# A change to a kernel

A Trainium2 kernel in raw Bass. Each change is traced through the code before it is run; then its result is given, and at the end why.

## The inputs

From the reference program:

~~~python
D_MODEL = 1024
BATCH = 1
SEQ = 512
DEPTH = 2
GRID_W = 64
CTX_LEN = 256
N_MIXERS = 2
N_ATT = (DEPTH + 1) // 2
N_RWKV = DEPTH // 2
HEAD_DIM = 64
ATT_Q_HEADS = D_MODEL // HEAD_DIM
ATT_KV_HEADS = ATT_Q_HEADS // 4
ATT_GROUP = ATT_Q_HEADS // ATT_KV_HEADS
WINDOW = 128
BLOCK = 128
ROPE_BASE = 10000.0
RWKV_HEADS = D_MODEL // HEAD_DIM
DECAY_LORA = 64
ICLR_LORA = 64
GATE_LORA = 128
D_FF = 4 * D_MODEL
NORM_EPS = 1e-6
GN_EPS = 64e-5
NEG_INF = -1e30
F32 = jnp.float32
PLE_DIM = 256
N_EVEN = (DEPTH + 1) // 2
N_ODD = DEPTH // 2
DA_HEADS = 4
DA_HEAD_DIM = 64
DA_V_DIM = 2 * DA_HEAD_DIM
DA_QK_WIDTH = DA_HEADS * 2 * DA_HEAD_DIM
DA_WIDTH = DA_HEADS * DA_V_DIM
HG_HEADS = 4
HG_KDIM = 128
HG_VDIM = 128
HG_KWIDTH = HG_HEADS * HG_KDIM
HG_WIDTH = HG_HEADS * HG_VDIM
HG_CHUNK = 64
DL_HEADS = 16
DL_HEAD_DIM = D_MODEL // DL_HEADS
DL_PAIRS = ((128, 1), (512, 4), (2048, 16))
FFN_DIM = 4 * D_MODEL
ROPE_THETA = 500000.0
ROT_DIM = 64 // 4
ALPHA = (2 * DEPTH) ** 0.25
def setup_inputs(seed=0):
    out = dict(first_inputs(seed))
    for name, value in second_inputs(seed + 1).items():
        if name != "x":
            out[name + "_2"] = value
    return out
def setup_inputs(seed=0):
    import zlib
    import numpy as np
    out = dict(_drawn_inputs(seed))
    spreads = {}
    factors = {'ada_b': 2.792,
     'att_q_gain': 8.0,
     'att_k_gain': 8.0,
     'att_sink': 8.0,
     'rwkv_w1': 5.484,
     'rwkv_w2': 5.829,
     'rwkv_gn_g': 3.213,
     'rwkv_gn_b': 46.947,
     'da_lambda_2': 5.601,
     'da_subln_g_2': 64.0,
     'hg_lb_logits_2': 26.859,
     'hg_norm_g_2': 64.0,
     'ple_norm_g_2': 4.297,
     'ln1_g_2': 4.101,
     'ln1_b_2': 4.279,
     'ln2_g_2': 4.182,
     'ln2_b_2': 4.528}
    for name, (base, spread) in spreads.items():
        noise = np.random.default_rng([zlib.crc32(name.encode()), seed]).standard_normal(out[name].shape)
        drawn = base * np.exp(spread * noise) if base else spread * noise
        out[name] = jnp.asarray(drawn.astype(out[name].dtype))
    for name, factor in factors.items():
        out[name] = (out[name] * factor).astype(out[name].dtype)
    return out
~~~

## The kernel

This version passes the check below. Parts that the changes do not touch are left out, as marked.

~~~python
from contextlib import ExitStack
import math
import numpy as np
import concourse.bass as bass
from concourse import mybir
P = 128
F32 = mybir.dt.float32
F32R = mybir.dt.float32r
ALU = mybir.AluOpType
ACT = mybir.ActivationFunctionType
AX = mybir.AxisListType
MUL, ADD, SUB, MAX, MIN = ALU.mult, ALU.add, ALU.subtract, ALU.max, ALU.min
T = 512
TC = 256
TT = T + TC
CH = 64
# ... lines 17 to 24 left out
    at = 0
# ... lines 26 to 36 left out
class Sig:
# ... lines 38 to 40 left out
    def up(self, *key, by=1):
        self.n += by
        assert not self.final or self.value[key] == self.n, (self.name, key)
        self.value[key] = self.n
        return self.sem, by
    def at(self, *key):
        assert not self.final or key in self.value, (self.name, key)
        return self.sem, self.value.get(key, 1)
    def all(self):
        return self.sem, max(self.value.values(), default=1)
    def now(self):
# ... lines 52 to 69 left out
        for kind, q in MLP_STEPS:
# ... lines 71 to 96 left out
def _units():
    out, of_panel, held = [], {}, {}
    started = {}
    for p, (_, stage, kc) in enumerate(PANELS):
# ... lines 101 to 103 left out
        nb = 2 if stage in ("feat", "odd") else 3
# ... lines 105 to 112 left out
def program(nc, ins, out_d, scratch):
    ctx = ExitStack()
    uid = [0]
    def alloc(stack, shape, dt=F32, name="t"):
        uid[0] += 1
        return stack.enter_context(nc.sbuf_tensor(f"{name}{uid[0]}", shape, dt))
    sigs = []
    def sig(name):
        sigs.append(Sig(ctx, nc, name))
        return sigs[-1]
    def after(e, *done):
        for s in done:
            e.wait_ge(*s.all())
    B = [ctx.enter_context(nc.psum_tensor(f"ps{i}", [P, 512], F32)) for i in range(8)]
    CST = alloc(ctx, [P, 5, P], name="cst")
# ... lines 128 to 137 left out
    ID, ONES, BONES = CST[:, 0, :], CST[:, 1, :], CST[:, 2, :]
# ... lines 139 to 147 left out
    BOTH = [MAIN, CTX]
# ... lines 149 to 170 left out
        p, kc, m, _, held, _ = UNITS[u]
# ... lines 172 to 178 left out
        p, kc, m, _, _, _ = UNITS[u]
# ... lines 180 to 282 left out
        def __init__(self, name, st, src, hi, lo, segs, layer, which, banks, order, room=None):
# ... lines 284 to 373 left out
    AUNITS = []
# ... lines 375 to 387 left out
        o, n, _ = BOTH[s]
# ... lines 389 to 584 left out
    NSM = alloc(st2, [P, 3, 4, 8], name="nsm")
# ... lines 586 to 595 left out
    def att_pe(e):
# ... lines 597 to 610 left out
        def out(n):
# ... lines 612 to 614 left out
            nb = len(blocks)
# ... lines 616 to 644 left out
    def att_act(e):
# ... lines 646 to 655 left out
        def soft(n):
            nb, s, sm = len(AUNITS[n][2]), S4[n % 3], NSM[:, n % 3, :, :]
# ... lines 658 to 703 left out
    def att_dve(e):
# ... lines 705 to 717 left out
        def maxima(n):
            g, q0, blocks, nw, mask = AUNITS[n]
            nb, s, sm = len(blocks), S4[n % 3], NSM[:, n % 3, :, :]
# ... lines 721 to 729 left out
        def soft(n):
            g, nb, s, sm = AUNITS[n][0], len(AUNITS[n][2]), S4[n % 3], NSM[:, n % 3, :, :]
# ... lines 732 to 768 left out
        def __init__(self, u0, mm, ac, dv, src, segs, add, tail, then, ready=None):
# ... lines 770 to 829 left out
    class Mlp:
        def __init__(self, stage, src, segs, st, HH, HL, gate, alpha, tick, norm, tail=None, then=(), bank_read=None):
# ... lines 832 to 855 left out
        def key(self, t):
            kind, q, m, s, u, f = self.tiles[t]
            return ("unit", u) if s == len(self.segs) - 1 else ("tile", t)
        def free(self, e, t):
            if t >= 0:
                kind, f = self.tiles[t][0], self.tiles[t][5]
# ... lines 862 to 978 left out
    def mlp0_dve(e):
        for i in range(18):
            n1.dve_step(e, i)
            if i == 1:
                dve_lo(e, mlp0.u0 + 1)
# ... lines 984 to 990 stand in the diff
    XX = alloc(stF, [P, 8, TT], name="xx")
    XMH, XML = alloc(stF, [P, 8, TT], F32R, "xmh"), alloc(stF, [P, 8, TT], F32R, "xml")
    BS = alloc(stF, [P, 8, T], name="bs")
    st3 = ExitStack()
    RS = alloc(st3, [P, TT], name="rs")
    st3.close()
    SCN = alloc(stF, [P, T], name="scn")
    MX = [alloc(stF, [P, TT], name="mx") for _ in range(2)]
    LR = [alloc(stF, [P, TT], name="lr"), alloc(stF, [64, TT], name="lr")]
# ... lines 1000 to 1005 stand in the diff
    XSAVE, ATS = scratch["xs"], scratch["at"]
    fn_ac, fn_dv = sig("fnorm_act"), sig("fnorm_dve")
    ft_mm, ft_ac, ft_dv = sig("feat_mm"), sig("feat_act"), sig("feat_dve")
    scn_in, x_out = sig("scn_in"), sig("x_saved")
    tm_out = [sig(f"tile{i}_stored") for i in range(12)]
    ft_po = sig("feat_pool")
# ... lines 1012 to 1017 stand in the diff
    MIXES = [(1, BOTH, 1, 0), (4, BOTH, 1, 1), (5, [MAIN], 2, 2), (0, [MAIN], 8, 4), (2, BOTH, 8, 12), (3, BOTH, 8, 20)]
    DECAYS = [(d, m, sg) for m in range(8) for sg in BOTH for d in range(2)]
    KV = [(m, s) for m in range(8) for s in range(2)]
    def fe_dst(idx, m, sg):
        o, n, _ = sg
        return FE[o // CH:(o + n) // CH, :, idx, m, :].rearrange("c p t -> p c t")
# ... lines 1024 to 1031 left out
    def alone(e, s):
        if s.n:
            e.wait_ge(*s.now())
    def feat_pe(e):
# ... lines 1036 to 1038 left out
        def tile(g, i, s):
            t = FT_ORDER.index((g, i, s))
            mu, segs, nu, u0 = MIXES[g]
            sg = segs[s]
            if t > 3:
                e.wait_ge(*ft_ac.at("evac", *FT_ORDER[t - 4]))
            u = FU + u0 + i
            hi, lo = unit(u)
            out = B[t % 4][:, 0:sg[1]]
            e.wait_ge(*w_lo.at(u))
            for k in range(8):
                xh, xl = XMH[:, k, sg[0]:sg[0] + sg[1]], XML[:, k, sg[0]:sg[0] + sg[1]]
                if i == 0 and s == 0:
                    e.wait_ge(*ft_dv.at("mix", g, k))
                e.matmul(out, hi[:, k, :], xh, start=k == 0, stop=False)
                e.matmul(out, lo[:, k, :], xh, start=False, stop=False)
                x = e.matmul(out, hi[:, k, :], xl, start=False, stop=k == 7)
                if i == nu - 1 and s == len(segs) - 1 and k < 7:
                    x.then_inc(*ft_mm.up("mixed", g, k))
            x.then_inc(*ft_mm.up(*ft_key(g, i, s)))
            if i == nu - 1 and s == len(segs) - 1:
                ft_mm.also("mixed", g, 7)
        def together(g):
            mu, segs, nu, u0 = MIXES[g]
            todo = [(i, s) for i in range(nu) for s in range(len(segs))]
            for i, s in todo:
                t = FT_ORDER.index((g, i, s))
                if t > 3:
                    e.wait_ge(*ft_ac.at("evac", *FT_ORDER[t - 4]))
            for k in range(8):
                e.wait_ge(*ft_dv.at("mix", g, k))
                for i, s in todo:
# ... lines 1071 to 1079 left out
                    if k == 7:
                        x.then_inc(*ft_mm.up(*ft_key(g, i, s)))
                if k < 7:
                    x.then_inc(*ft_mm.up("mixed", g, k))
            ft_mm.also("mixed", g, 7)
        def decay(q):
            d, m, (o, n, c) = DECAYS[q]
            rows = slice(64 * d, 64 * d + 64)
            if q == 0:
                e.wait_ge(*ft_ac.at("w2", 1))
            if q > 1:
                e.wait_ge(*ft_ac.at("dec", q - 2))
            e.matmul(B[4 + q % 2][:, 0:n], TM[10 + m // 4][rows, m % 4 * P:m % 4 * P + P], LR[0][rows, o:o + n],
                     start=True, stop=True).then_inc(*ft_mm.up("dec", q))
        def knorm(t):
            m, s = KV[t]
            o, n, _ = BOTH[s]
            e.wait_ge(*ft_po.at("ksq", t))
            if t > 0:
                e.wait_ge(*ft_dv.at("floor", t - 1))
            else:
                e.wait_ge(*ft_ac.at("dec", 31))
            e.matmul(B[4][:, 0:n], BONES, TM[4 * (t % 3) + 3][:, 0:n], start=True, stop=True).then_inc(*ft_mm.up("ksum", t))
        def rates(m):
            for s, (o, n, _) in enumerate(BOTH):
                if m > 0:
                    e.wait_ge(*ft_ac.at("at", m - 1, s))
                else:
                    e.wait_ge(*ft_ac.at("a2"))
                e.matmul(B[6 + s][:, 0:n], A2[:, m * P:m * P + P], LR[1][:, o:o + n], start=True,
                         stop=True).then_inc(*ft_mm.up("at", m, s))
        def bonus(m):
            e.wait_ge(*ft_dv.at("rk", m))
            if m > 0:
                e.wait_ge(*ft_ac.at("bonus", m - 1))
            else:
                e.wait_ge(*ft_ac.at("at", 7, 0))
            e.matmul(B[6][:, :], BONES, BS[:, m, :], start=True, stop=True).then_inc(*ft_mm.up("bonus", m))
# ... lines 1118 to 1123 left out
            rates(i)
        for t in range(18):
            if t < 16:
                tile(4, *KV[t])
            if 0 < t < 17:
# ... lines 1129 to 1136 stand in the diff
        for s, (o, n, c) in enumerate(BOTH):
            e.wait_ge(*n3.mm.at(s))
            e.activation(RS[:, o:o + n], B[6 + s][:, 0:n], ACT.Ln, scale=1.0 / 1024, bias=vec("e6")).then_inc(*fn_ac.up("ln", s))
            e.wait_ge(*fn_ac.at("ln", s))
            e.activation(RS[:, o:o + n], RS[:, o:o + n], ACT.Exp, scale=-0.5).then_inc(*fn_ac.up("r", s))
        for s, sg in enumerate(BOTH):
# ... lines 1143 to 1150 left out
        def mix(g, before=lambda k: None):
            mu, segs, nu, u0 = MIXES[g]
            a, z = segs[0][0], segs[-1][0] + segs[-1][1]
            for k in range(8):
                e.wait_ge(*ft_dv.at("mx", g, k))
                if g:
                    e.wait_ge(*ft_mm.at("mixed", g - 1, k))
                e.activation(XMH[:, k, a:z], MX[k % 2][:, a:z], ACT.Copy).then_inc(*ft_ac.up("mix", g, k))
# ... lines 1159 to 1163 left out
        def decays_in(k):
            if k == 2:
                for s, (o, n, c) in enumerate(BOTH):
                    e.wait_ge(*ft_mm.at(*ft_key(0, 0, s)))
# ... lines 1168 to 1171 left out
        def rates_in(k):
            if k == 2:
                for s, (o, n, c) in enumerate(BOTH):
                    e.wait_ge(*ft_mm.at(*ft_key(1, 0, s)))
# ... lines 1176 to 1179 left out
        def gates_in(k):
            if k in (2, 3):
                e.wait_ge(*ft_mm.at(*ft_key(2, k - 2, 0)))
# ... lines 1183 to 1193 left out
        e.activation(A2[:, :], RW[p % RING][0:64, 1024:2048], ACT.Copy).then_inc(*ft_ac.up("a2"))
        for h in range(2):
            e.activation(TM[10 + h], RW[p % RING][:, h * T:h * T + T], ACT.Copy).then_inc(*ft_ac.up("w2", h))
        e.wait_ge(*ft_dv.at("nb"))
        for i in range(8):
            e.wait_ge(*ft_mm.at(*ft_key(3, i, 0)))
            e.activation(BS[:, i, :], B[ft_bank(3, i, 0)][:, :], ACT.Copy).then_inc(*ft_ac.up("evac", 3, i, 0))
            nexthi(3, i)
            for q in range(4 * i, 4 * i + 4):
                d, m, (o, n, c) = DECAYS[q]
                j = 2 * (q % 4)
                e.wait_ge(*ft_mm.at("dec", q))
                if q > 3:
                    e.wait_ge(*ft_dv.at("scan", q - 4))
                e.activation(TM[j][:, 0:n], B[4 + q % 2][:, 0:n], ACT.Sigmoid,
                             bias=NB[:, 8 * d + m:8 * d + m + 1]).then_inc(*ft_ac.up("dec", q))
            for s, (o, n, c) in enumerate(BOTH):
                e.wait_ge(*ft_mm.at("at", i, s))
                if i:
                    e.wait_ge(*at_out[s].at(i - 1))
                e.activation(TM[8 + s][:, 0:n], B[6 + s][:, 0:n], ACT.Sigmoid, bias=NB[:, 16 + i:17 + i]).then_inc(
                    *ft_ac.up("at", i, s))
        mix(4)
        def krest(t):
# ... lines 1218 to 1222 left out
            e.activation(nr, nr, ACT.Ln).then_inc(*ft_ac.up("kln", t))
            e.wait_ge(*ft_ac.at("kln", t))
            e.activation(nr, nr, ACT.Exp, scale=-0.5, bias=vec("l10")).then_inc(*ft_ac.up("kinv", t))
        def kbonus(m):
            e.wait_ge(*ft_mm.at("bonus", m))
            e.activation(BS[:, m, :], B[6][:, :], ACT.Copy).then_inc(*ft_ac.up("bonus", m))
        for t in range(18):
            if t < 16:
# ... lines 1231 to 1233 left out
                e.wait_ge(*ft_mm.at(*ft_key(4, m, s)))
                tm_free_k(e, t, j)
                e.activation(TM[j][:, 0:n], B[ft_bank(4, m, s)][:, 0:n], ACT.Copy).then_inc(*ft_ac.up("evac", 4, m, s))
# ... lines 1237 to 1243 left out
        for t in range(16):
# ... lines 1245 to 1247 left out
            e.wait_ge(*ft_mm.at(*ft_key(5, m, s)))
            tm_free_v(e, t)
            e.activation(TM[i][:, 0:n], B[ft_bank(5, m, s)][:, 0:n], ACT.Copy).then_inc(*ft_ac.up("evac", 5, m, s))
            if s == 1:
                nexthi(5, m)
    def tm_free_k(e, t, j):
        if t > 2:
            if j % 4 < 3:
                e.wait_ge(*tm_out[j].at("k", t - 3))
# ... lines 1257 to 1264 left out
        elif j < 8:
            q = max(x for x in range(32) if 2 * (x % 4) == j - j % 2)
            if j % 2:
                e.wait_ge(*tm_out[j].at(q))
            else:
                e.wait_ge(*ft_dv.at("scan", q))
        else:
            e.wait_ge(*ft_mm.at("dec", 31))
# ... lines 1273 to 1279 stand in the diff
        k = max(x for x in range(16) if x % 3 == i // 4)
        if i % 4 < 3:
            e.wait_ge(*tm_out[i].at("k", k))
        if i % 4 == 0 and KV[k][1] == 0:
            e.wait_ge(*ft_dv.at("rkk", k))
# ... lines 1285 to 1288 left out
    def feat_dve(e):
# ... lines 1290 to 1308 left out
        e.tensor_copy(NB[:, 0:24], VEC[:, a:a + 24]).then_inc(*ft_dv.up("nb"))
        def low(g, k):
            segs = MIXES[g][1]
            a, z = segs[0][0], segs[-1][0] + segs[-1][1]
            e.wait_ge(*ft_ac.at("mix", g, k))
            e.tensor_tensor(XML[:, k, a:z], MX[k % 2][:, a:z], XMH[:, k, a:z].bitcast(F32),
                            SUB).then_inc(*ft_dv.up("mix", g, k))
        def mix(g, before=lambda k: None):
# ... lines 1317 to 1348 left out
        for i in range(8):
            nextlo(3, i)
            for q in range(4 * i, 4 * i + 4):
                d, m, (o, n, c) = DECAYS[q]
                j = 2 * (q % 4)
                e.wait_ge(*ft_ac.at("dec", q))
                if q > 3:
                    e.wait_ge(*tm_out[j + 1].at(q - 4))
# ... lines 1357 to 1359 left out
        def kfloor(t):
            n = BOTH[KV[t][1]][1]
            e.wait_ge(*ft_mm.at("ksum", t))
            e.tensor_scalar(TM[4 * (t % 3) + 3][:, 0:n], B[4][:, 0:n], 1e-24, 2.0 ** 20, MAX,
                            MUL).then_inc(*ft_dv.up("floor", t))
        def krest(t):
# ... lines 1366 to 1368 left out
            e.wait_ge(*ft_ac.at("kinv", t))
# ... lines 1370 to 1383 left out
        for t in range(18):
            if 0 < t < 17:
                kfloor(t - 1)
            if t < 16:
# ... lines 1388 to 1391 left out
                e.wait_ge(*ft_ac.at("evac", 4, m, s))
                e.tensor_scalar(TM[j + 1][:, 0:n], TM[j][:, 0:n], vec("kk", m), None, MUL).then_inc(*ft_dv.up("kk", t))
                if s == 1:
                    nextlo(4, m)
            if 0 < t < 17:
                if t - 1 == 0:
# ... lines 1398 to 1403 stand in the diff
                nextlo(5, m)
            else:
# ... lines 1406 to 1411 stand in the diff
            tm_free_k(e, t, j + 3)
            e.wait_ge(*ft_dv.at("kk", t))
            alone(e, ft_po)
            e.tensor_tensor(TM[j + 3][:, 0:n], TM[j + 1][:, 0:n], TM[j + 1][:, 0:n], MUL).then_inc(*ft_po.up("ksq", t))
    def feat_sp(e):
# ... lines 1417 to 1419 left out
        for i in range(8):
            sp_panels(e, min(PIDX["r", 0] + (i + 4) // 2, PIDX["kr", 0] + 1))
            e.wait_ge(*ft_ac.at("evac", 3, i, 0))
            e.dma_start(fe_dst(1, i, MAIN), BS[:, i, :].rearrange("p (c t) -> p c t", t=CH)).then_inc(*r_out.up(i, by=16))
            for q in range(4 * i, 4 * i + 4):
# ... lines 1425 to 1427 left out
                e.dma_start(fe_dst(0 if d == 0 else 5, m, sg), TM[j + 1][:, 0:n].rearrange(
                    "p (c t) -> p c t", t=CH)).then_inc(*tm_out[j + 1].up(q, by=16))
            for s, (o, n, _) in enumerate(BOTH):
                e.wait_ge(*ft_ac.at("at", i, s))
                e.dma_start(ATS[i, :, o:o + n], TM[8 + s][:, 0:n]).then_inc(*at_out[s].up(i, by=16))
        def rates(t):
# ... lines 1434 to 1438 left out
            else:
                e.wait_ge(*ft_dv.at("scan", 31))
                e.wait_ge(*ft_mm.at("dec", 31))
# ... lines 1442 to 1444 left out
        for t in range(16):
# ... lines 1446 to 1448 left out
            for idx, x, done in ((3, 1, "kkn"), (4, 2, "b"), (2, 0, "kmod")):
                e.wait_ge(*ft_dv.at(done, t))
                e.dma_start(fe_dst(idx, m, BOTH[s]), TM[j + x][:, 0:n].rearrange(
                    "p (c t) -> p c t", t=CH)).then_inc(*tm_out[j + x].up("k", t, by=16))
            if t < 13:
                rates(t + 3)
        for t in range(16):
# ... lines 1456 to 1464 stand in the diff
    stC.close()
    IA, IR, IT = scratch["ia"], scratch["ir"], scratch["it"]
    stL = ExitStack()
    LATE = alloc(stL, [P, 12320], name="late")
    CM = alloc(stL, [P, 2, P], name="cm")
    def late(at, *shape):
        x = LATE[:, at:at + math.prod(shape)]
        return x.rearrange("p (a b) -> p a b", a=shape[0]) if len(shape) == 2 else x.rearrange(
            "p (a b c) -> p a b c", a=shape[0], b=shape[1])
# ... lines 1474 to 1480 stand in the diff
    stW = ExitStack()
    MG = alloc(stW, [P, 2, P], name="mg")
    ML = alloc(stW, [P, 2, 2, CH], name="ml")
    EYE = alloc(stW, [P, 16, 16], name="eye")
# ... lines 1485 to 1491 left out
    UV = [[x_room[0], x_room[1]], [x_room[2], x_room[3]]]
# ... lines 1493 to 1505 left out
    sn_mm, sn_ac, sn_dv = [[sig(f"scan_{x}{d}") for d in range(2)] for x in ("mm", "act", "dve")]
    sn_po = sig("scan_pool")
    sn_ld, sn_y, sn_x = [[sig(f"scan_{x}{d}") for d in range(2)] for x in ("in", "y_stored", "inv_in")]
    sn_v = [[sig(f"scan_v{d}_{j}") for j in range(2)] for d in range(2)]
    sn_d = [sig(f"scan_decays_in{d}") for d in range(2)]
    rd_bo, rd_y = sig("bonus_in"), [sig(f"y_in{d}") for d in range(2)]
    sn_a, sn_g, sn_r = sig("blocks_out"), sig("blocks_in"), sig("inverses_out")
    sn_set, sn_tab, sn_zero, x_back = sig("scan_set"), sig("scan_tables"), sig("scan_zeroed"), sig("x_back")
    CHUNKS = [[8, 9, 10, 11] + list(range(8)), [11, 10, 9, 8] + list(range(7, -1, -1))]
    NCH = 12
    MID = CH // 2 - 1
    def is_main(i):
        return i >= 4
    def is_late(i):
        return i >= NCH - 2
# ... lines 1521 to 1530 stand in the diff
                yield "z", BOTHD, i, 1
                yield "q4", BOTHD, i, 1
            if new:
                yield "g", (1,), i + 2, 4
            if now:
                yield "x4", BOTHD, i, 2
                yield "q5", BOTHD, i, 1
            if new:
                yield "bt", (0,), i + 2, 2
# ... lines 1540 to 1553 stand in the diff
            if is_main(i):
                yield "y", (0,), i, 0
                yield "y", (1,), i, 0
    BOTHD = (0, 1)
    SEGS = list(scan_order())
    STILES = [("y" if seg == "ys" else seg, d, i, k) for seg, ds, i, n in SEGS for d in ds for k in range(n)]
    TURNS = [tile for tile in STILES if tile[0] != "y"]
    SPLACE = {tile: n for n, tile in enumerate(TURNS)}
    def sbank(*tile):
        return B[tile[1]] if tile[0] == "y" else B[2 + SPLACE[tile] % 6]
    def sbank_free(e, *tile):
        if tile[0] == "y":
            if tile[2] > 4:
# ... lines 1567 to 1581 stand in the diff
        return t[d, par].rearrange("(h b) n -> h (b n)", b=4)[:, 0:CH * CH].rearrange("h (s t) -> s h t", t=CH)
    def side(h, d):
        return half(h % 2 ^ d)
    def scan_pe(e):
        scan_start(e)
        def place(d, i):
            return AR[d][i % 3], GG[d][i % 3], UV[d][i % 2], XT[d][i % 2]
        def g(d, i):
            ar, bk, n2 = AR[d][i % 3], BK[d], 2 if is_main(i) else 1
            e.wait_ge(*sn_dv[d].at("tilde", i))
            e.wait_ge(*sn_ac[d].at("b2", i))
            for hf in range(2):
                for j in range(4):
                    for par in range(2):
                        h, rows = 8 * hf + 2 * j + par, half(par)
                        x = e.matmul(sbank("g", d, i, 2 * hf + par)[:, j * P:j * P + n2 * CH],
                                     bk[rows, h // 2, par:par + 2, :].rearrange("p a t -> p (a t)"),
                                     ar[rows, h // 2, 0:n2, :].rearrange("p a t -> p (a t)"), start=True, stop=True)
                x.then_inc(*sn_mm[d].up("g", i, hf))
        def bt(d, i):
            for j in range(8):
                for par in range(2):
                    x = e.transpose(sbank("bt", d, i, par)[:, j * CH:j * CH + CH],
# ... lines 1605 to 1616 stand in the diff
                    e.wait_ge(*sn_x[d].at("xa", i, 1))
                else:
                    e.wait_ge(*sn_dv[d].at("x4", i, 0))
            for j in range(8):
                for d in range(2):
                    for h in (2 * j, 2 * j + 1):
                        x = e.matmul(sbank(seg, d, i, 0)[side(h, d), j * CH:j * CH + CH],
                                     GG[d][i % 3][half(h % 2), h, 0:CH], XA[d][half(h % 2), j, :], start=True, stop=True)
                    if j == 7:
                        x.then_inc(*sn_mm[d].up(seg, i))
        def x4(i):
            for d in range(2):
                e.wait_ge(*sn_dv[d].at("q4", i, 0))
# ... lines 1630 to 1642 left out
        def x5(i):
            for d in range(2):
                e.wait_ge(*sn_dv[d].at("q5", i, 0))
                e.wait_ge(*sn_dv[d].at("x4", i, 1))
                for h in range(16):
                    rows, col = side(h, d), h // 2 * CH
                    x = e.matmul(sbank("x5", d, i, 0)[rows, col:col + CH], QQ[d][rows, h // 2, :],
                                 XT[d][i % 2][rows, h // 2, :], start=True, stop=True)
# ... lines 1651 to 1657 stand in the diff
                    for h in (2 * j, 2 * j + 1):
                        oth = half(1 - h % 2)
                        x = e.matmul(sbank("z", d, i, 0)[side(h, d), j * CH:j * CH + CH], G[oth, h, 0:CH], uv[oth, h, :],
                                     start=j == 0, stop=False)
                    if j == 7:
                        x.then_inc(*sn_mm[d].up("zv", i))
            for d in range(2):
                e.wait_ge(*(sn_dv[d].at("state", i - 1) if i else sn_set.at("s", d)))
# ... lines 1666 to 1674 left out
        def u(i):
            for d in range(2):
                e.wait_ge(*sn_ac[d].at("z", i, 0))
                e.wait_ge(*sn_dv[d].at("x5", i, 0))
# ... lines 1679 to 1686 left out
        def ys(i):
            for j in range(8):
                for d in range(2):
# ... lines 1690 to 1693 left out
                    if j == 7:
                        x.then_inc(*sn_mm[d].up("ys", i))
        def uready(d, i):
            e.wait_ge(*sn_ac[d].at("u", i, 0))
            e.wait_ge(*sn_dv[d].at("u", i, 0))
        def s(d, i):
            uready(d, i)
            e.wait_ge(*sn_ac[d].at("bt", i, 1))
            for h in range(16):
                x = e.matmul(sbank("s", d, i, 0)[half(h % 2), h // 2 * CH:h // 2 * CH + CH], BT[d][i % 3][:, h, :],
                             UV[d][i % 2][:, h, :], start=True, stop=True)
            x.then_inc(*sn_mm[d].up("s", i))
        def y(d, i):
            if i == NCH - 1:
                uready(d, i)
            e.wait_ge(*sn_mm[d].at("ys", i))
            for h in range(16):
# ... lines 1711 to 1717 stand in the diff
                for k in range(n):
                    sbank_free(e, "y" if seg == "ys" else seg, d, i, k)
            if seg in single:
                single[seg](ds[0], i)
            elif seg in both:
                both[seg](i)
            else:
                q(seg, i)
    def chunk_done(e, d, i):
        e.wait_ge(*sn_mm[d].at("y" if is_main(i) else "s", i))
    def scan_act(e):
# ... lines 1729 to 1734 left out
        def gates(d, i):
            e.wait_ge(*sn_dv[d].at("f", i))
            if i > 0:
                e.wait_ge(*sn_dv[d].at("tilde", i - 1))
            e.activation(EP[d][:, :, :], EM[d][:, :, :], ACT.Exp, scale=-DECAY).then_inc(*sn_ac[d].up("ep", i))
            e.activation(EM[d][:, :, :], EM[d][:, :, :], ACT.Exp, scale=DECAY).then_inc(*sn_ac[d].up("em", i))
        def b2(d, i):
            e.wait_ge(*sn_dv[d].at("b", i))
# ... lines 1743 to 1758 stand in the diff
                e.wait_ge(*sn_mm[d].at("u", i - 1))
            e.activation(ZZ[d][:, :, :], fl(sbank("z", d, i, 0)), ACT.Copy).then_inc(*sn_ac[d].up("z", i, 0))
        def u(d, i):
            e.wait_ge(*sn_mm[d].at("u", i))
            e.activation(UV[d][i % 2][half(0), 0:16:2, :], fl(sbank("u", d, i, 0))[half(0), :, :], ACT.Copy).then_inc(
                *sn_ac[d].up("u", i, 0))
        def y(d, i):
            e.wait_ge(*sn_mm[d].at("y", i))
            if is_late(i):
                late_free(e)
                e.activation(YA[d][:, CHUNKS[d][i], :, :], fl(sbank("y", d, i, 0)), ACT.Copy).then_inc(
                    *sn_ac[d].up("y", i, 0))
                return
            if i > 4:
                e.wait_ge(*sn_y[d].at(i - 1))
            e.activation(YY[d][:, :, :], fl(sbank("y", d, i, 0)), ACT.Copy).then_inc(*sn_ac[d].up("y", i, 0))
        def bt(d, i):
            e.wait_ge(*sn_mm[d].at("bt", i))
# ... lines 1777 to 1823 stand in the diff
    def scan_dve(e):
        scan_start(e)
        e.memset(ZERO[:, :], 0.0).then_inc(*sn_set.up("zero"))
        for d in range(2):
            e.memset(SS[d][:, :, :], 0.0).then_inc(*sn_set.up("s", d))
        e.scalar_tensor_tensor(out=CM[:, 0, :], in0=BONES, scalar=-1.0 / 64, in1=ID, op0=MUL,
# ... lines 1830 to 1834 left out
        def gates(d, i):
            D = LD[d][:, 4 * d, :, :]
            F = EM[d]
            e.wait_ge(*sn_d[d].at(i))
            if i > 0:
                e.wait_ge(*sn_dv[d].at("tilde", i - 1))
            e.tensor_scalar(F[:, :, 0:1], D[:, :, MID:MID + 1], -1.0, None, MUL).then_inc(*sn_dv[d].up("f0", i))
            e.tensor_tensor(F[:, :, 1:CH + 1], D, D[:, :, MID:MID + 1].broadcast_to([P, 8, CH]), SUB).then_inc(
                *sn_dv[d].up("f", i))
        def tilde(d, i, part):
# ... lines 1845 to 1847 left out
            past, now = slice(0, CH), slice(1, CH + 1)
# ... lines 1849 to 1851 left out
            if part == "keys":
                e.wait_ge(*sn_ac[d].at("em", i))
                e.wait_ge(*sn_ld[d].at(i))
                if i > 0:
                    e.wait_ge(*sn_mm[d].at("bt", i - 1))
                    e.wait_ge(*sn_ac[d].at("b2", i - 1))
                e.tensor_tensor(bk[:, :, 0, :], gb, b, MUL).then_inc(*sn_dv[d].up("b", i))
                e.tensor_tensor(bk[:, :, 1, :], gb, k, MUL).then_inc(*sn_dv[d].up("k", i))
                return
            if i > 2:
                e.wait_ge(*sn_mm[d].at("ys" if is_main(i - 3) else "z", i - 3))
            e.tensor_tensor(ar[:, :, 0, :], ga, kk, MUL).then_inc(*sn_dv[d].up("a", i))
            if is_main(i):
                e.tensor_tensor(ar[:, :, 1, :], gr, r, MUL).then_inc(*sn_dv[d].up("r", i))
            first, last = (down[:, :, 0], up[:, :, CH]) if d == 0 else (up[:, :, CH], down[:, :, 0])
            e.tensor_copy(fx[:, 0, :], first).then_inc(*sn_dv[d].up("fx0", i))
            e.tensor_copy(fx[:, 1, :], last).then_inc(*sn_dv[d].up("tilde", i))
        def u(d, i):
            e.wait_ge(*sn_mm[d].at("u", i))
            e.tensor_copy(UV[d][i % 2][half(1), 1:16:2, :], fl(sbank("u", d, i, 0))[half(1), :, :]).then_inc(
                *sn_dv[d].up("u", i, 0))
        def grown(d, i):
            if i:
                e.wait_ge(*sn_dv[d].at("state", i - 1))
            e.tensor_tensor(GS[d][:, :], FX[d][i % 3][:, 1, :], FX[d][(i + 1) % 3][:, 0, :], MUL).then_inc(
                *sn_dv[d].up("gs", i))
        def s(d, i):
            S, g = SS[d], GS[d]
            e.wait_ge(*sn_mm[d].at("s", i))
            if is_main(i):
                e.wait_ge(*sn_mm[d].at("ys", i))
            e.tensor_tensor(S[:, :, :], S[:, :, :], fl(sbank("s", d, i, 0)), ADD).then_inc(*sn_dv[d].up("s", i, 0))
            e.wait_ge(*sn_dv[d].at("gs", i))
            e.wait_ge(*sn_dv[d].at("s", i, 0))
            e.tensor_tensor(S[:, :, :], S[:, :, :], g[:, :].unsqueeze(2).broadcast_to([P, 8, CH]), MUL).then_inc(
                *sn_dv[d].up("state", i))
        def g(d, i):
# ... lines 1889 to 1894 left out
            for hf in range(2):
                e.wait_ge(*sn_mm[d].at("g", i, hf))
# ... lines 1897 to 1924 left out
        for i in range(-3, NCH):
            now, new, next_ = i >= 0, 0 <= i + 2 < NCH, i + 3 < NCH
# ... lines 1927 to 1982 left out
    def scan_sp(e):
# ... lines 1984 to 2024 left out
        for i in range(-3, NCH):
            new, next_ = 0 <= i + 2 < NCH, 0 <= i + 1 < NCH
# ... lines 2027 to 2275 left out
    class Ffn:
# ... lines 2277 to 2298 left out
        def load(self, e):
            e.dma_start(self.PT[:, :, :], ins[f"p{self.l}"].rearrange("p (k t) -> p k t", k=2)).then_inc(
                *self.ein.up("p", by=16))
            e.dma_start(self.W[:, :], ins["w"][PIDX["pp", self.l]]).then_inc(*self.ein.up("w", by=16))
# ... lines 2303 to 2548 left out
    def even_pe(e):
# ... lines 2550 to 2578 left out
        def turned(n):
            h, qb = DUNITS[n]
            S = S2[n % 3]
            if n > 0:
                e.wait_ge(*da_ac.at("pt", n - 1))
            e.wait_ge(*da_dv.at("prob", n))
            for b in range(qb + 1):
                x = e.transpose(B[4][:, b * P:b * P + P], S[:, 0, b * P:b * P + P], ID)
            x.then_inc(*da_mm.up("tr", n))
# ... lines 2588 to 2621 left out
        def head(h, s):
            x_ = h % 2
            QP, KP, QO, KS = HW[h]
            def intra(c):
                A, b = AAS[x_][c // 2 % 2], hbank(h, "a", c)
                r0, c0, hf = 64 * (c % 2), c * CH, CH // 2
# ... lines 2628 to 2818 left out
    def even_dve(e):
# ... lines 2820 to 2933 left out
        def head(h, s):
# ... lines 2935 to 2938 left out
            def intra(c):
                A, bk = AAS[x][c // 2 % 2], hbank(h, "a", c)
                r0, hf = 64 * (c % 2), CH // 2
# ... lines 2942 to 3067 left out
        def tile(t):
            if t > 1:
                e.wait_ge(*od_ac.at("tile", t - 2))
            x = hsrc(OXH, OXL, MAIN)
            pe_tile(e, OU + t, B[5 + t % 2][:, :], x if t else ffn0.tail.parts(e, 0, x)).then_inc(*od_mm.up("unit", OU + t))
# ... lines 3073 to 3119 left out
        for kind, i in OSTEPS:
# ... lines 3121 to 3138 left out
        def tile(t):
            e.wait_ge(*od_mm.at("unit", OU + t))
            if od_before(t) >= 0:
                e.wait_ge(*od_mm.at("turn", od_before(t)))
                if not is_v(t):
                    e.wait_ge(*od_dv.at("rope", od_before(t)))
            dst = OVT[t % 2] if is_v(t) else OTQ[2 * (t % 2)]
            e.activation(dst[:, :], B[5 + t % 2][:, :], ACT.Copy).then_inc(*od_ac.up("tile", t))
            act_hi(e, OU + t + 2)
# ... lines 3148 to 3166 left out
        for kind, i in OSTEPS:
# ... lines 3168 to 3231 left out
        for kind, i in OSTEPS:
# ... lines 3233 to 3488 left out
def kernel(**inputs):
# ... lines 3490 to 3492 left out
    nc = _bacc.Bacc("TRN2", target_bir_lowering=False, num_devices=1, dynamic_dma_scratch_size=1024)
    dt = mybir.dt.float32
    ins = {}
    for name, a in arrays.items():
# ... lines 3497 to 3503 stand in the diff
        "ia": nc.dram_tensor("s_ia", (2, 2, 32, 1040), dt, kind="Internal").ap(),
        "ir": nc.dram_tensor("s_ir", (2, 2, 32, 1040), dt, kind="Internal").ap(),
        "it": nc.dram_tensor("s_it", (2, 2, 32, 1040), dt, kind="Internal").ap(),
        "ys": nc.dram_tensor("s_ys", (2, 8, P, 8 * CH), dt, kind="Internal").ap(),
    }
    out = nc.dram_tensor("out_0", (P, 8 * T), dt, kind="ExternalOutput").ap()
    program(nc, ins, out, scratch)
# ... lines 3511 to 3514 left out
~~~

## The check

Each version is built for the chip and then run in the instruction-level simulator with its race detector on. The run must end, and the outputs must be finite and agree with the reference within bounds. A version can fail by a data race, a semaphore race, a deadlock, NaN or inf, wrong values, a read of memory that it has not written, or a refusal by the build. The simulator fills memory that was never written with NaN and refuses most reads of bytes that still belong to an earlier tile.

## Change 1, to the kernel above

~~~diff
--- before.py
+++ after.py
@@ -984,7 +984,7 @@
             if i == 11:
                 dve_lo(e, mlp0.u0 + 2)
         mlp0.dve(e)
-    FE, BON, YS = scratch["fe"], scratch["bon"], scratch["ys"]
+    FE, VTM, BON, YS = scratch["fe"], scratch["vt"], scratch["bon"], scratch["ys"]
     stF = ExitStack()
     split_buffers("feat", stF, 1)
     H = alloc(stF, [P, 8, TT], name="h")
@@ -1000,6 +1000,7 @@
     A2 = alloc(stF, [64, 1024], name="a2")
     AT = [alloc(stF, [P, T], name="at"), SCN[:, :], LR[0][:, 0:T]]
     NB = alloc(stF, [P, 24], name="nb")
+    VS = [alloc(stF, [P, 4, P], name="vs") for _ in range(3)]
     stF.close()
     TM = [X[:, i, :] for i in range(8)]
     TM += [CR[:, 2 * i:2 * i + 2, :].rearrange("p a b -> p (a b)") for i in range(4)]
@@ -1012,6 +1013,7 @@
     at_out = [sig(f"rates{s}_stored") for s in range(2)]
     at_in = [sig(f"rates{j}_in") for j in range(3)]
     r_out, bon_out = sig("r_stored"), sig("bonus_stored")
+    vs_out = [sig(f"v{i}_stored") for i in range(3)]
     unit_done["feat"] = ft_mm
     FU = FIRST["feat"]
     raw_read[PIDX["loraB"]] = (ft_ac, ("w2", 1))
@@ -1129,8 +1131,19 @@
                 knorm(t - 1)
             if t > 2 and KV[t - 3][1] == 0:
                 bonus(KV[t - 3][0])
-        for t in range(16):
-            tile(5, *KV[t])
+        def turned(t):
+            m, s = KV[t]
+            e.wait_ge(*ft_ac.at("evac", 5, m, s))
+            if t > 1:
+                e.wait_ge(*ft_dv.at("vs", t - 2))
+            for j in range(BOTH[s][1] // P):
+                x = e.transpose(B[4 + t % 2][:, j * P:j * P + P], TM[t % 12][:, j * P:j * P + P], ID)
+            x.then_inc(*ft_mm.up("turned", t))
+        for t in range(17):
+            if t < 16:
+                tile(5, *KV[t])
+            if t > 0:
+                turned(t - 1)
     def feat_act(e):
         after(e, mlp0.mm, mlp0.dv, ad_dv)
         act_hi(e, FU)
@@ -1273,7 +1286,7 @@
     def tm_free_v(e, t):
         i = t % 12
         if t > 11:
-            e.wait_ge(*tm_out[i].at("v", t - 12))
+            e.wait_ge(*ft_mm.at("turned", t - 12))
             if KV[t - 12][1] == 0:
                 e.wait_ge(*ft_dv.at("bon", KV[t - 12][0]))
             return
@@ -1398,6 +1411,14 @@
                     e.wait_ge(*r_out.at(7))
                 krest(t - 1)
         mix(5)
+        def turned(t):
+            m, s = KV[t]
+            nb = BOTH[s][1] // P
+            e.wait_ge(*ft_mm.at("turned", t))
+            if t > 2:
+                e.wait_ge(*vs_out[t % 3].at(t - 3))
+            e.tensor_copy(VS[t % 3][:, 0:nb, :], B[4 + t % 2][:, 0:nb * P].rearrange("p (b n) -> p b n", n=P)).then_inc(
+                *ft_dv.up("vs", t))
         for t in range(16):
             m, s = KV[t]
             if s == 1:
@@ -1406,6 +1427,9 @@
                 e.wait_ge(*ft_ac.at("evac", 5, m, s))
                 e.wait_ge(*ft_ac.at("bonus", m))
                 e.tensor_tensor(BS[:, m, :], BS[:, m, :], TM[t % 12][:, :], MUL).then_inc(*ft_dv.up("bon", m))
+            if t > 0:
+                turned(t - 1)
+        turned(15)
     def feat_pool(e):
         for t in range(16):
             n, j = BOTH[KV[t][1]][1], 4 * (t % 3)
@@ -1456,9 +1480,12 @@
             m, s = KV[t]
             n = BOTH[s][1]
             sp_panels(e, PIDX["vr", 0] + min(3, (m + 5) // 2))
-            e.wait_ge(*ft_ac.at("evac", 5, m, s))
-            e.dma_start(fe_dst(6, m, BOTH[s]), TM[t % 12][:, 0:n].rearrange(
-                "p (c t) -> p c t", t=CH)).then_inc(*tm_out[t % 12].up("v", t, by=16))
+            o = BOTH[s][0]
+            e.wait_ge(*ft_dv.at("vs", t))
+            for par in range(2):
+                e.dma_start(VTM[par, o:o + n, m * CH:m * CH + CH].rearrange("(b p) n -> p b n", p=P),
+                            VS[t % 3][:, 0:n // P, par * CH:par * CH + CH]).then_inc(
+                                *vs_out[t % 3].up(*((t,) if par else (t, "even")), by=16))
             if s == 0:
                 e.wait_ge(*ft_dv.at("bon", m))
                 e.dma_start(BON[:, m, :], BS[:, m, :]).then_inc(*bon_out.up(m, by=16))
@@ -1474,7 +1501,6 @@
     LD = [late(2560 * d, 5, 8, CH) for d in range(2)]
     EP = [late(5120 + 520 * d, 8, CH + 1) for d in range(2)]
     EM = [late(6160 + 520 * d, 8, CH + 1) for d in range(2)]
-    VV = [[late(7200 + 1024 * d + 512 * j, 8, CH) for j in range(2)] for d in range(2)]
     BK = [late(9248 + 1536 * d, 8, 3, CH) for d in range(2)]
     YA = [late(4096 * d, 8, 8, CH) for d in range(2)]
     BO = late(8192, 8, T)
@@ -1521,10 +1547,10 @@
     def late_free(e):
         for d in range(2):
             e.wait_ge(*sn_dv[d].at("tilde", NCH - 1))
-            e.wait_ge(*sn_mm[d].at("v", NCH - 1, 1))
+            e.wait_ge(*sn_mm[d].at("bt", NCH - 1))
     def scan_order():
         for i in range(-2, NCH):
-            now, new, next_ = i >= 0, i + 2 < NCH, 0 <= i + 1 < NCH
+            now, new = i >= 0, i + 2 < NCH
             if new:
                 yield "g", (0,), i + 2, 4
             if now:
@@ -1540,14 +1566,10 @@
                 yield "bt", (1,), i + 2, 2
             if now:
                 yield "x5", BOTHD, i, 1
-            if next_:
-                yield "v", (0,), i + 1, 2
             if is_main(i):
                 yield "ys", BOTHD, i, 1
             if now:
                 yield "u", BOTHD, i, 1
-            if next_:
-                yield "v", (1,), i + 1, 2
             if 0 <= i < NCH - 1:
                 yield "s", (0,), i, 1
                 yield "s", (1,), i, 1
@@ -1567,15 +1589,15 @@
                 e.wait_ge(*sn_ac[tile[1]].at("y", tile[2] - 1, 0))
         elif SPLACE[tile] >= 6:
             seg, d, i, k = TURNS[SPLACE[tile] - 6]
-            if seg in ("bt", "v", "z", "u"):
+            if seg in ("bt", "z", "u"):
                 e.wait_ge(*sn_ac[d].at(seg, i, k))
-            if seg not in ("bt", "v", "z"):
+            if seg not in ("bt", "z"):
                 e.wait_ge(*sn_dv[d].at(seg, i, k))
     def half(par):
         return slice(64 * par, 64 * par + 64)
     fl = lambda b: b[:, :].rearrange("p (a t) -> p a t", t=CH)
     def scan_start(e):
-        after(e, ft_mm, ft_ac, ft_dv, ft_po, r_out, bon_out, *tm_out)
+        after(e, ft_mm, ft_ac, ft_dv, ft_po, r_out, bon_out, *tm_out, *vs_out)
     def blocks(t):
         return t.rearrange("d a p n -> (d a p) n")[:, 0:16 * CH].rearrange("p (i t) -> p i t", t=CH)[:, :, 0:16]
     def heads(t, d, par):
@@ -1605,12 +1627,6 @@
                                     BK[d][half(par), j, par:par + 2, :].rearrange("p a t -> p (a t)"),
                                     ID[half(par), 64 * par:64 * par + 64])
             x.then_inc(*sn_mm[d].up("bt", i))
-        def v(d, i):
-            e.wait_ge(*sn_v[d][i % 2].at(i))
-            for hf in range(2):
-                for j in range(4):
-                    x = e.transpose(sbank("v", d, i, hf)[0:64, j * P:j * P + P], VV[d][i % 2][:, 4 * hf + j, :], ID)
-                x.then_inc(*sn_mm[d].up("v", i, hf))
         def q(seg, i):
             for d in range(2):
                 if seg == "q4":
@@ -1651,7 +1667,7 @@
                 x.then_inc(*sn_mm[d].up("x5", i))
         def z(i):
             for d in range(2):
-                e.wait_ge(*sn_ac[d].at("v", i, 1))
+                e.wait_ge(*sn_v[d][i % 2].at(i))
             for j in range(8):
                 for d in range(2):
                     ar, G, uv, xt = place(d, i)
@@ -1711,7 +1727,7 @@
                 x = e.matmul(sbank("y", d, i, 0)[side(h, d), h // 2 * CH:h // 2 * CH + CH], UV[d][i % 2][:, h, :],
                              GG[d][i % 3][:, h, CH:P], start=False, stop=h > 13)
             x.then_inc(*sn_mm[d].up("y", i))
-        single = {"g": g, "bt": bt, "v": v, "s": s, "y": y}
+        single = {"g": g, "bt": bt, "s": s, "y": y}
         both = {"x4": x4, "x5": x5, "z": z, "u": u, "ys": ys}
         for seg, ds, i, n in SEGS:
             for d in ds:
@@ -1743,16 +1759,22 @@
             if i > 0:
                 e.wait_ge(*sn_mm[d].at("bt", i - 1))
             e.activation(BK[d][:, :, 2, :], BK[d][:, :, 0, :], ACT.Copy).then_inc(*sn_ac[d].up("b2", i))
+        def load_decays(d, i):
+            if i > 0:
+                e.wait_ge(*sn_dv[d].at("tilde", i - 1))
+            e.dma_start(LD[d][:, 4 * d, :, :], FE[CHUNKS[d][i], :, 5 * d, :, :]).then_inc(*sn_d[d].up(i, by=16))
         def load(d, i):
             c, first = CHUNKS[d][i], 1 if CHUNKS[d][i] < 8 else 2
             if i > 0:
                 e.wait_ge(*sn_dv[d].at("tilde", i - 1))
-            e.dma_start(LD[d][:, 4 * d, :, :], FE[c, :, 5 * d, :, :]).then_inc(*sn_d[d].up(i, by=16))
             e.dma_start(LD[d][:, first - d:5 - d, :, :], FE[c, :, first:5, :, :]).then_inc(*sn_ld[d].up(i, by=16))
         def load_v(d, i):
             if i > 1:
-                e.wait_ge(*sn_mm[d].at("v", i - 2, 1))
-            e.dma_start(VV[d][i % 2][:, :, :], FE[CHUNKS[d][i], :, 6, :, :]).then_inc(*sn_v[d][i % 2].up(i, by=16))
+                chunk_done(e, d, i - 2)
+            for par in range(2):
+                c = CHUNKS[d][i]
+                e.dma_start(UV[d][i % 2][half(1 - par), par:16:2, :], VTM[par, c * CH:c * CH + CH, :].rearrange(
+                    "t (h n) -> t h n", n=CH)).then_inc(*sn_v[d][i % 2].up(*((i,) if par else (i, "even")), by=16))
         def z(d, i):
             e.wait_ge(*sn_mm[d].at("z", i))
             if i > 0:
@@ -1777,47 +1799,34 @@
             for par in range(2):
                 e.activation(BT[d][i % 3][:, par:16:2, :], fl(sbank("bt", d, i, par)), ACT.Copy).then_inc(
                     *sn_ac[d].up("bt", i, par))
-        def v(d, i):
-            for hf in range(2):
-                src = sbank("v", d, i, hf)[0:64, :].rearrange("p (j a c) -> p j a c", j=4, a=2)
-                e.wait_ge(*sn_mm[d].at("v", i, hf))
-                e.activation(UV[d][i % 2][0:64, 8 * hf + 1:8 * hf + 8:2, :], src[:, :, 1, :], ACT.Copy).then_inc(
-                    *sn_ac[d].up("vo", i, hf))
-                e.activation(UV[d][i % 2][64:128, 8 * hf:8 * hf + 8:2, :], src[:, :, 0, :], ACT.Copy).then_inc(
-                    *sn_ac[d].up("v", i, hf))
-        load(0, 0)
-        load(1, 0)
+        load_decays(0, 0)
+        load_decays(1, 0)
         for i in range(-3, NCH):
             new, next_ = 0 <= i + 2 < NCH, i + 3 < NCH
             if i >= 0:
                 z(0, i)
                 z(1, i)
             if next_:
+                load(0, i + 3)
                 gates(0, i + 3)
                 gates(1, i + 3)
+                load(1, i + 3)
             if new:
                 bt(0, i + 2)
                 bt(1, i + 2)
             if next_:
                 b2(0, i + 3)
             if 0 <= i + 1 < NCH:
-                if i > 0:
-                    chunk_done(e, 0, i - 1)
-                    chunk_done(e, 1, i - 1)
-                v(0, i + 1)
+                load_v(0, i + 1)
+                load_v(1, i + 1)
             for d in range(2):
                 if i >= 0:
                     u(d, i)
-            if 0 <= i + 1 < NCH:
-                v(1, i + 1)
             if next_:
                 b2(1, i + 3)
             if i + 4 < NCH:
-                load(0, i + 4)
-                load(1, i + 4)
-            if 0 <= i + 3 < NCH:
-                load_v(0, i + 3)
-                load_v(1, i + 3)
+                load_decays(0, i + 4)
+                load_decays(1, i + 4)
             for d in range(2):
                 if is_main(i):
                     y(d, i)
@@ -3497,7 +3506,8 @@
         ins[name] = nc.dram_tensor("in_" + name, a.shape, dt, kind="ExternalInput").ap()
     ins["w"] = nc.dram_tensor("in_w", (NPANELS, P, 2048), dt, kind="ExternalInput").ap()
     scratch = {
-        "fe": nc.dram_tensor("s_fe", (12, P, 7, 8, CH), dt, kind="Internal").ap(),
+        "fe": nc.dram_tensor("s_fe", (12, P, 6, 8, CH), dt, kind="Internal").ap(),
+        "vt": nc.dram_tensor("s_vt", (2, TT, 8 * CH), dt, kind="Internal").ap(),
         "at": nc.dram_tensor("s_at", (8, P, TT), dt, kind="Internal").ap(),
         "bon": nc.dram_tensor("s_bon", (P, 8, T), dt, kind="Internal").ap(),
         "xs": nc.dram_tensor("s_xs", (P, 8, T), dt, kind="Internal").ap(),
~~~

### Trace

**Step 1. The hunks in order.**
- Names `VTM`. Adds `VS`, three [128,4,128] buffers in `stF`. Adds three semaphores `vs_out`.
- `feat_pe`: `turned(t)` transposes `TM[t % 12]` into `B[4 + t % 2]` and counts in `ft_mm`.
- `tm_free_v`: waits on `turned` where it waited on `tm_out[i].at("v", ...)`.
- `feat_dve`: `turned(t)` copies the bank into `VS[t % 3]`.
- `feat_sp`: the "v" store from `TM` with `tm_out` is replaced by two stores from `VS` with `vs_out`.
- `VV` goes; `late_free` waits on "bt"; the "v" segments leave `scan_order`, `sbank_free`, `scan_pe` and `scan_act`.
- `scan_start` also waits on `*vs_out`.
- `z` waits on `sn_v`; `load` is split; `load_v` writes `UV` directly.
- `fe` shrinks from 7 to 6 planes; `vt` is (2, 768, 512).

**Step 2. `turned` on the PE: banks and operands.**
Is B[4] free at `turned(0)`? Its last printed user is `knorm(15)`, read by `kfloor(15)`. `tile(5, 0, 0)` waits for `ft_dv.at("mix", 5, k)`, and `mix(5)` follows that loop on the DVE queue, so the count is past floor 15. B[5] last held "dec" 31, read by ACT well before "evac", 5. Feature tiles use `B[t % 4]`, so they stay clear. Within the loop, t=2 reuses B[4] after `ft_dv.at("vs", 0)`. A transpose from SBUF with `ID` into a PSUM bank is legal. Four blocks of 128 fp32 columns fill one 2 KiB bank, and CTX uses two blocks.

**Step 3. `VS` and the layout.**
`TM` holds channel by token, so the bank holds token `j*128+p` by channel n. The DVE copy puts that in `VS[p, b, n]`. SP writes `VTM[par, o+b*128+p, m*64+n]` from channel `par*64+n`, which is head 2m+par. `load_v` reads 64 tokens of chunk c into heads `par:16:2` at `half(1 - par)`. The old code put odd heads in rows 0:64 and even heads in 64:128, which agrees. The `u` copies write the complementary halves. Values are right.

**Step 4. `VS` reuse and the loop of waits.**
At t=3 DVE waits for `vs_out[0].at(0)`, which is 32 after two stores of 16. Both stores are needed for 32, and no later store on that semaphore starts before `vs` 3, so the two cannot be confused with others. Can PE, DVE and SP stall? PE runs tile t+1, then `turned(t)`, needing `vs` t-2. DVE at t+1 does "bon" or `nextlo`, then `turned(t)`. SP at t waits for `vs` t, having already asked for panels up to `(m+5)//2`. At m=0 that is panel 2, units 0 to 5 if a panel holds two units, ahead of what DVE converts. The body of `sp_panels` is left out. No cycle shows here. The last tile, t=15, ends with `turned(15)`, inside the PE loop's trip t=16 and after the DVE loop.

**Step 5. `tm_free_v`.**
For t=12, TM[0] is rewritten after `turned` 0 and, main being s=0, after "bon" 0. No DMA reads `TM` in this phase any longer, so the two readers are covered.

**Step 6. The waits that went with the removed store.**
The removed line was `.then_inc(*tm_out[t % 12].up("v", t, by=16))`, and it raised all twelve semaphores. Which of the twelve still get an increment? Decay stores raise `tm_out[j + 1]` with `j = 2 * (q % 4)`: 1, 3, 5, 7. The key stores raise `tm_out[j + x]` with j in 0, 4, 8 and x in 0, 1, 2: 0, 1, 2, 4, 5, 6, 8, 9, 10. The union is 0 to 10. Index 11 is missing. It was raised only by "v" at t=11.

Could another line raise it? Rate stores use `at_out`, r uses `r_out`, bonus uses `bon_out`. `tm_free_v` waits on "k" only where `i % 4 < 3`, consistent with 11 having no "k" store. A few lines of `feat_sp` are left out (1417-1419, 1425-1427, 1434-1438, 1442-1444, 1446-1448); the printed naming gives none of them a reason to store TM[11].

**Step 7. Who waits on `tm_out[11]`?**
`scan_start` still runs `after(e, ft_mm, ft_ac, ft_dv, ft_po, r_out, bon_out, *tm_out, *vs_out)`. `after` does `e.wait_ge(*s.all())` for each, and `all` returns `max(self.value.values(), default=1)`. With no key ever recorded, `value` is empty and the result is `wait_ge(tile11_stored, 1)`. The count stays 0. `alone` has the guard `if s.n`, but `after` has none. `up` and `at` carry asserts on a missing key; `all` has none, so building the program does not object at that line. `scan_pe` and `scan_dve` both open with `scan_start(e)`, so PE and DVE stop there for ever. The debugging page of the Trainium skill names an unsatisfiable semaphore wait as a usual cause of a hang.

**Step 8. The remaining places.**
`late_free`: YA and BO cover LD, EP, EM and BK. "tilde" 11 ends the DVE reads, and "bt" 11 follows `g` 11 on the PE queue, so BK's readers are covered.
`load_v` for i waits `chunk_done(i-2)`: "y" for a main chunk, "s" otherwise, the last PE reads of that `UV` slot. Its two DMAs make 32, and `z` waits for the full count on each d before any matmul; `s` and `y` come later on the same queue.
`load_decays(d, i+4)` waits "tilde" i+3, and the "keys" part waits `sn_ld`, raised by `load`. `load(0, i + 3)` precedes `gates` on ACT and waits only "tilde" i+2, a finished earlier chunk. No new cycle shows.
FE planes 0 to 5 remain in use; plane 6 has no printed user left.
Space: `VS` adds 6144 bytes per partition to `stF`, whose total cannot be formed from the printed lines.

**Step 9. Weighing.**
The new data path is ordered and its layout agrees. The certain fault is the leftover member of `*tm_out`: semaphore 11 lost its only increment while `scan_start` waits for it to reach 1. Every schedule meets it, before any scan instruction. A refusal for space in `stF` would come earlier but nothing printed supports it. The forecast is a deadlock at the start of the scan.

Verdict before the run: it deadlocks (chance of passing: 5 in 100).

### Result

The version deadlocked.

~~~text
DeadlockException: Deadlock detected!
simulate(): machine quiescent with 5 timeline(s) still parked — deadlock:
  Core 0: PE is stuck at I-8011 (EventSemaphore, just before kernel.py:1619): tile11_stored (Sem156) is 0 and must be >= 1. Nothing found on this core adds to it.
  Core 0: SP is stuck at I-37273 (EventSemaphore, just before kernel.py:1996): tile11_stored (Sem156) is 0 and must be >= 1. Nothing found on this core adds to it.
  Core 0: PL is stuck at I-35865 (EventSemaphore, just before kernel.py:1978): tile11_stored (Sem156) is 0 and must be >= 1. Nothing found on this core adds to it.
  Core 0: DVE is stuck at I-25320 (EventSemaphore, just before kernel.py:1835): tile11_stored (Sem156) is 0 and must be >= 1. Nothing found on this core adds to it.
  Core 0: ACT is stuck at I-32474 (EventSemaphore, just before kernel.py:1746): tile11_stored (Sem156) is 0 and must be >= 1. Nothing found on this core adds to it.
~~~

## Trying a fix

Steps 6 and 7 found it. All five stuck lines, PE, SP, PL, DVE and ACT, name tile11_stored (Sem156) at 0 against 1. The repair drops this semaphore where `tm_out` is made, so that no `*tm_out` wait can include it; the eleven remaining members all keep a store.

~~~diff
--- before.py
+++ after.py
@@ -1009,5 +1009,5 @@
     ft_mm, ft_ac, ft_dv = sig("feat_mm"), sig("feat_act"), sig("feat_dve")
     scn_in, x_out = sig("scn_in"), sig("x_saved")
-    tm_out = [sig(f"tile{i}_stored") for i in range(12)]
+    tm_out = [sig(f"tile{i}_stored") for i in range(11)]
     ft_po = sig("feat_pool")
     at_out = [sig(f"rates{s}_stored") for s in range(2)]
~~~

Indices 0 to 10 each have a printed store, so `scan_start` can pass. The readers of `TM[11]` are covered by `ft_mm` and `ft_dv`, and the stores from `VS` by `vs_out`. Printed uses of `tm_out[i]` are guarded by `i % 4 < 3`; an index of 11 in a left-out line would stop the build. The larger risk is a fault in the scan that the deadlock hid, in the new `load_v` or the split loads, though their waits look complete. Chance of passing: 83 in 100.

The patched version passed the check.

The run confirms that the kernel now ends with correct outputs in the simulator; the patched version was not run on a chip. The patch cures the fault and gives up no order, since `tile11_stored` counted no store. Filtering the list in `scan_start`, the only printed wait over the whole list, would do the same there. The forecast's "Printed uses of `tm_out[i]` are guarded by `i % 4 < 3`" is too wide: `tm_out[j].at(q)` under `if j % 2` and `tm_out[j + 1].at(q - 4)` carry no such guard, but reach at most 7.

## Why change 1 failed

A wait for at least a count needs an increment that can reach it. Here `default=1` in `all` turned an unused signal into a wait for 1. Before the change, the "v" store at t = 11 was the only printed increment of this signal; `all` then gave 16, and that store reached it. The Trainium skill's page on debugging hangs lists unsatisfiable semaphore waits as a cause, so a chip would hang too (not run).

The trace in hindsight. Step 6 decided it, by listing which of the twelve signals keep an increment and finding 11 absent; step 7 tied that to `default=1` in `all`. Both hold.

Step 6 set aside left-out lines of `feat_sp`; the message confirms that nothing raises the signal. Step 4 rested partly on a guess, "if a panel holds two units", with `sp_panels` left out. That all five engines reached the scan's start settles its stall doubt. The space doubt in steps 8 and 9 is settled as well, since the version was built and simulated. The scan orderings in step 8 were not reached in the failing run; the patched version keeps those lines and passed.

To carry over. When a change removes increments from members of a list of semaphores, recount which members still have an increment and find every wait over the whole list, including helpers whose default target for an unused signal is not zero.
